# A change to a kernel

A Trainium2 kernel in Tile for eight cores. Each change is traced through the code before it is run; then its result is given, and at the end why.

## The inputs

From the reference program:

~~~python
D_MODEL = 2048
BATCH = 1
SEQ = 256
DEPTH = 1
D_A = D_MODEL
HGRN_HEAD_DIM = 128
N_HGRN_HEADS = D_A // HGRN_HEAD_DIM
D_B = D_MODEL
CONV_GROUP_DIM = 128
N_CONV_GROUPS = D_B // CONV_GROUP_DIM
CONV_WIDTH = 3
D_MIX = D_A + D_B
CHUNK = 64
PLE_DIM = 256
EPS = 1e-6
IN_SIZES = (D_A, D_A, D_A, D_A, D_A, D_B, D_B, D_B, D_B)
D_IN_TOTAL = sum(IN_SIZES)
IN_SPLITS = tuple(int(s) for s in np.cumsum(IN_SIZES)[:-1])
kernel_name = 'hymba_hgrn2_shortconv_bidir_encoder'
_drawn_inputs = setup_float32
def setup_float32(seed: int = 0) -> dict:
    key = jax.random.key(0)
    ks = jax.random.split(key, 13)
    nrm = jax.random.normal
    return {
        'x': nrm(ks[0], (BATCH, SEQ, D_MODEL), jnp.float32),
        'p': nrm(ks[1], (DEPTH, BATCH, SEQ, PLE_DIM), jnp.float32),
        'norm_w': 1.0 + 0.02 * nrm(ks[2], (DEPTH, D_MODEL), jnp.float32),
        'w_in': nrm(ks[3], (DEPTH, D_MODEL, D_IN_TOTAL), jnp.float32) * D_MODEL ** -0.5,
        'lb_theta': 0.1 * nrm(ks[4], (2, DEPTH + 1, D_A), jnp.float32),
        'hgrn_norm_w': 1.0 + 0.02 * nrm(ks[5], (DEPTH, D_A), jnp.float32),
        'conv_w': nrm(ks[6], (DEPTH, CONV_WIDTH, D_B), jnp.float32) * CONV_WIDTH ** -0.5,
        'conv_norm_w': 1.0 + 0.02 * nrm(ks[7], (DEPTH, D_B), jnp.float32),
        'w_out': nrm(ks[8], (DEPTH, D_MIX, D_MODEL), jnp.float32) * D_MIX ** -0.5,
        'w_ple': nrm(ks[9], (DEPTH, PLE_DIM, D_MODEL), jnp.float32) * PLE_DIM ** -0.5,
        'w_ple_gate': nrm(ks[10], (DEPTH, D_MODEL, D_MODEL), jnp.float32) * D_MODEL ** -0.5,
        'final_norm_w': 1.0 + 0.02 * nrm(ks[11], (D_MODEL,), jnp.float32),
    }
def setup_float32(seed=0):
    import zlib
    import numpy as np
    out = dict(_drawn_inputs(seed))
    spreads = {}
    factors = {'norm_w': 3.346,
     'lb_theta': 8.0,
     'hgrn_norm_w': 8.0,
     'conv_norm_w': 8.0,
     'final_norm_w': 2.913}
    for name, (base, spread) in spreads.items():
        noise = np.random.default_rng([zlib.crc32(name.encode()), seed]).standard_normal(out[name].shape)
        drawn = base * np.exp(spread * noise) if base else spread * noise
        out[name] = __import__('jax').numpy.asarray(drawn.astype(out[name].dtype))
    for name, factor in factors.items():
        out[name] = (out[name] * factor).astype(out[name].dtype)
    return out
def setup_inputs():
    return {k: jnp.asarray(v).astype(jnp.bfloat16) for k, v in setup_float32(0).items()}
~~~

## The kernel

This version passes the check below.

~~~python
import concourse.bass as bass
from concourse import mybir
C8 = ("core_a", "core_b", "hbm")
F32 = mybir.dt.float32
BF16 = mybir.dt.bfloat16
AF = mybir.ActivationFunctionType
OP = mybir.AluOpType
AX = mybir.AxisListType
EPS = 1e-6
D = 2048
T = 256
KT = 16
def input_shard_spec():
    return {
        "lb_theta": (None, None, C8),
        "hgrn_norm_w": (None, C8),
        "conv_w": (None, None, C8),
        "conv_norm_w": (None, C8),
        "w_out": (None, None, C8),
        "w_ple": (None, None, C8),
        "w_ple_gate": (None, None, C8),
        "final_norm_w": (C8,),
    }
def kernel(tc, ins, outs):
    nc = tc.nc
    out = outs[0]
    groups = [list(range(8))]
    from contextlib import ExitStack
    with ExitStack() as es:
        pool = es.enter_context(tc.tile_pool(name="main", bufs=1))
        psum = es.enter_context(tc.tile_pool(name="ps", bufs=3, space=bass.MemoryType.PSUM))
        psg = es.enter_context(tc.tile_pool(name="psg", bufs=5, space=bass.MemoryType.PSUM))
        def sb(shape, dt, name):
            return pool.tile(shape, dt, name=name, tag=name)
        def tg(shape, dt, name, tag, bufs=1):
            return pool.tile(shape, dt, name=name, tag=tag, bufs=bufs)
        def pp():
            return psum.tile([128, 512], F32, name="proj", tag="proj")
        def pg(dt=F32):
            n = 512 if dt == F32 else 1024
            return psg.tile([128, n], dt, name="gla", tag="gla")
        ET = mybir.EngineType
        es.enter_context(tc.manual_schedule(engines={ET.Activation, ET.DVE, ET.PE, ET.Pool}))
        Pl, Ve, Sc, PE = nc.gpsimd, nc.vector, nc.scalar, nc.tensor
        mm = PE.matmul
        wz = sb([128, 512], BF16, "wz")
        Ve.memset(wz[:], 0.0)
        ident = sb([128, 128], BF16, "ident")
        Pl.memset(ident[:], 0.0)
        Pl.affine_select(out=ident[:], in_=ident[:], compare_op=OP.not_equal, fill=1.0, base=0,
                         pattern=[[-1, 128]], channel_multiplier=1)
        identf = sb([128, 128], F32, "identf")
        Pl.memset(identf[:], 0.0)
        Pl.affine_select(out=identf[:], in_=identf[:], compare_op=OP.not_equal, fill=1.0, base=0,
                         pattern=[[-1, 128]], channel_multiplier=1)
        ones = sb([128, 128], BF16, "ones")
        Ve.memset(ones[:], 1.0)
        onesf = sb([128, 128], F32, "onesf")
        Ve.memset(onesf[:], 1.0)
        mhalf = sb([128, 4], F32, "mhalf")
        Ve.memset(mhalf[:], -0.5)
        dummy = sb([128, 4], F32, "dummy")
        x = tg([128, 2, D], BF16, "x", "x")
        xd = ins["x"][0, :, :].rearrange("(i p) c -> p i c", p=128)
        nwr = sb([16, 128], BF16, "nwr")
        def load_x(eng, qd):
            eng.dma_start(out=x[:, :, qd * 512:(qd + 1) * 512], in_=xd[:, :, qd * 512:(qd + 1) * 512])
        load_x(Sc, 0)
        Sc.dma_start(out=nwr[:], in_=ins["norm_w"][0, :].rearrange("(r c) -> r c", c=128))
        load_x(Sc, 1)
        Sc.activation(dummy[:], mhalf[:], AF.Tanh)
        NR = 8 + 6 + 2
        vecs = sb([NR, 128], BF16, "vecs")
        pid = nc.sync.partition_id()
        SECS = ["q", "v", "ff", "fb", "za", "bg", "cg", "hb", "zb"]
        w = {}
        for n, s in enumerate(["ff", "fb", "q", "v", "za", "cg", "hb", "zb", "bg"]):
            si = SECS.index(s)
            w[s] = tg([128, KT, 256], BF16, "w_" + s, "w", 9)
            np_ = 4 if n < 2 else 2
            for hf in range(np_):
                kk = KT // np_
                nc.sync.dma_start(
                    out=w[s][:, hf * kk:(hf + 1) * kk, :],
                    in_=ins["w_in"][0, hf * kk * 128:(hf + 1) * kk * 128, bass.ds(pid * 256 + si * D, 256)].rearrange(
                        "(kt p) c -> p kt c", p=128),
                )
                if n == 0 and hf < 2:
                    load_x(nc.sync, 2 + hf)
            if n == 1:
                nc.sync.dma_start(out=vecs[0:8, :], in_=ins["lb_theta"][:, :, :].rearrange("d j (h c) -> (d j h) c", c=128))
                nc.sync.dma_start(out=vecs[8:14, :], in_=ins["conv_w"][0, :, :].rearrange("j (h c) -> (j h) c", c=128))
                nc.sync.dma_start(out=vecs[14:16, :], in_=ins["conv_norm_w"][0, :].rearrange("(r c) -> r c", c=128))
                hgb = sb([128, 256], BF16, "hgb")
                nc.sync.dma_start(out=hgb[:], in_=ins["hgrn_norm_w"][0, :].unsqueeze(0).to_broadcast([128, 256]))
        p_nat = sb([128, 2, 256], BF16, "p_nat")
        nc.sync.dma_start(out=p_nat[:], in_=ins["p"][0, 0, :, :].rearrange("(i p) c -> p i c", p=128))
        wple = sb([128, 2, 256], BF16, "wple")
        nc.sync.dma_start(out=wple[:], in_=ins["w_ple"][0, :, :].rearrange("(kt p) c -> p kt c", p=128))
        wo = [tg([128, KT, 256], BF16, f"wo{b}", "w", 9) for b in range(2)]
        for qf in range(4):
            nc.sync.dma_start(
                out=wo[qf // 2][:, (qf % 2) * 8:(qf % 2 + 1) * 8, :],
                in_=ins["w_out"][0, qf * 1024:(qf + 1) * 1024, :].rearrange("(kt p) c -> p kt c", p=128))
        x_own = sb([128, 2, 256], BF16, "x_own")
        nc.sync.dma_start(out=x_own[:], in_=ins["x"][0, :, bass.ds(pid * 256, 256)].rearrange("(i p) c -> p i c", p=128))
        wg = tg([128, KT, 256], BF16, "wg", "w", 9)
        for hf in range(2):
            nc.sync.dma_start(
                out=wg[:, hf * 8:(hf + 1) * 8, :],
                in_=ins["w_ple_gate"][0, hf * 1024:(hf + 1) * 1024, :].rearrange("(kt p) c -> p kt c", p=128))
        fw = sb([128, 256], BF16, "fw")
        nc.sync.dma_start(out=fw[:], in_=ins["final_norm_w"][:].unsqueeze(0).to_broadcast([128, 256]))
        oal = [sb([128, 8, 256], BF16, f"oal{i}") for i in range(2)]
        obl = [sb([128, 8, 256], BF16, f"obl{i}") for i in range(2)]
        bsl = [sb([128, 8, 1], F32, f"bsl{i}") for i in range(2)]
        hal = [sb([128, 8, 256], BF16, "hal0")] + [sb([128, 8, 128], BF16, f"hal1{j}") for j in range(2)]
        falt = [sb([128, 2, 8, 65], F32, f"fal{i}") for i in range(2)]
        fal = [falt[i][:, n, :, :] for i in range(2) for n in range(2)]
        dsts = [d[:] for d in oal + obl + bsl + hal] + fal
        coll = es.enter_context(tc.collective(replica_groups=groups, shared_outs=dsts, sems=len(dsts)))
        slot = iter(range(len(dsts)))
        def send(dst, src):
            sem = coll.sems[next(slot)]
            inc = coll.remote_dma_broadcast_einops(dst, src, remote_sem=sem, repeat="R p f -> S p R f")
            coll.wait_inc(sem, inc, acquire=[dst])
        maskf = sb([128, 2, 128], F32, "maskf")
        Pl.memset(maskf[:], 1.0)
        Pl.affine_select(out=maskf[:, 0, :], in_=maskf[:, 0, :], compare_op=OP.is_ge, fill=0.0, base=0,
                         pattern=[[1, 128]], channel_multiplier=-1)
        Pl.affine_select(out=maskf[:, 1, :], in_=maskf[:, 1, :], compare_op=OP.is_ge, fill=0.0, base=0,
                         pattern=[[-1, 128]], channel_multiplier=1)
        mask = sb([128, 2, 128], mybir.dt.uint16, "mask")
        Pl.tensor_copy(mask[:], maskf[:])
        onesr = sb([128, T], F32, "onesr")
        Pl.memset(onesr[:], 1.0)
        A = [sb([128, 4, 128], BF16, f"A{d}") for d in range(2)]
        for d in range(2):
            Pl.memset(A[d][:], 0.0)
        vz = sb([128, 2, 2, 256], BF16, "vz")
        Pl.memset(vz[:], 0.0)
        upad = sb([128, 2, 258], F32, "upad")
        Pl.memset(upad[:], 0.0)
        def projT_into(ps, s, k0, k1):
            for k in range(k0, k1):
                for j in range(2):
                    mm(ps[:, j * 256:(j + 1) * 256], lhsT=w[s][:, k, j * 128:(j + 1) * 128],
                       rhs=xT[:, k, :], start=(k == 0 and j == 0), stop=(k == KT - 1), skip_group_check=True)
        def projT(s, hooks=()):
            ps = pp()
            hooks = dict(hooks)
            for k in range(KT):
                if k in hooks:
                    hooks[k]()
                projT_into(ps, s, k, k + 1)
            return ps[:].rearrange("p (h t) -> p h t", h=2)
        def projN(s, hooks=()):
            ps = pp()
            hooks = dict(hooks)
            for i in range(2):
                for k in range(KT):
                    if i * 8 + k // 2 in hooks and k % 2 == 0:
                        hooks[i * 8 + k // 2]()
                    mm(ps[:, i * 256:(i + 1) * 256], lhsT=xT[:, k, i * 128:(i + 1) * 128],
                       rhs=w[s][:, k, :], start=(k == 0), stop=(k == KT - 1))
            return ps
        wup = pp()
        for _ in range(6):
            mm(wup[:], lhsT=wz[:, 0:128], rhs=wz[:], start=True, stop=True)
        def columns(rows, n, name):
            pvt = pg(BF16)
            PE.transpose(pvt[:, 0:n], rows, ident[0:n, 0:n])
            t = sb([128, n], F32, name)
            Ve.tensor_copy(t[:], pvt[:, 0:n])
            return t
        nwc = columns(nwr[:, :], 16, "nwc")
        xT = sb([128, KT, T], BF16, "xT")
        ss = sb([128, 2, 4], F32, "ss")
        sqj = sb([128, 512], BF16, "sqj")
        sqk = sb([128, 512], BF16, "sqk")
        def xtr(k0, n):
            pt = pg(BF16)
            for kk in range(n):
                for i in range(2):
                    PE.transpose(pt[:, kk * 256 + i * 128: kk * 256 + (i + 1) * 128],
                                 x[:, i, (k0 + kk) * 128:(k0 + kk + 1) * 128], ident[:])
            return pt
        def evac_v(pt, k0, n):
            for kk in range(n):
                Ve.tensor_scalar(xT[:, k0 + kk, :], pt[:, kk * 256:(kk + 1) * 256], nwc[:, k0 + kk:k0 + kk + 1], None, OP.mult)
        def evac_a(pt, k0, n):
            for kk in range(n):
                Sc.activation(xT[:, k0 + kk, :], pt[:, kk * 256:(kk + 1) * 256], AF.Copy, scale=nwc[:, k0 + kk:k0 + kk + 1])
        def sq_v(qd, i):
            xs = x[:, i, qd * 512:(qd + 1) * 512]
            Ve.scalar_tensor_tensor(sqk[:], xs, 1.0, xs, OP.mult, OP.mult, accum_out=ss[:, i, qd:qd + 1])
        def sq_a(qd, i):
            Sc.activation(sqj[:], x[:, i, qd * 512:(qd + 1) * 512], AF.Square, accum_out=ss[:, i, qd:qd + 1])
        evac_v(xtr(0, 4), 0, 4)
        evac_a(xtr(4, 4), 4, 4)
        psf = pp()
        projT_into(psf, "ff", 0, 4)
        sq_v(0, 0)
        evac_v(xtr(8, 4), 8, 4)
        projT_into(psf, "ff", 4, 8)
        sq_a(0, 1)
        evac_a(xtr(12, 2), 12, 2)
        evac_v(xtr(14, 2), 14, 2)
        projT_into(psf, "ff", 8, 16)
        sq_a(1, 1)
        sq_a(2, 1)
        sq_a(3, 1)
        sq_v(1, 0)
        sq_v(2, 0)
        sq_v(3, 0)
        ms = sb([128, 2], F32, "ms")
        Ve.tensor_reduce(ms[:], ss[:], AX.X, OP.add)
        Ve.tensor_scalar(ms[:], ms[:], 1.0 / D, EPS, OP.mult, OP.add)
        rstd = sb([128, 2], F32, "rstd")
        Pl.tensor_tensor(rstd[:], ms[:], mhalf[:, 0:2], OP.pow)
        def diag(col2):
            dg = tg([128, 2, 128], F32, "dg", "dg")
            for i in range(2):
                Ve.tensor_scalar(dg[:, i, :], identf[:], col2[:, i:i + 1], None, OP.mult)
            return dg
        def bcast_mm(dg):
            ps = pg()
            mm(ps[:, 0:256], lhsT=onesf[:], rhs=dg[:].rearrange("p i t -> p (i t)"), start=True, stop=True)
            return ps
        vt = sb([128, NR], F32, "vt")
        cw = vt[:, 8:14]
        cnw = vt[:, 14:16]
        lbd = sb([128, 2, 2], F32, "lbd")
        lbt = sb([128, 2, 2], F32, "lbt")
        ka = sb([128, 2, 2], F32, "ka")
        fbias = sb([128, 2, 2], F32, "fbias")
        kneg = sb([128, 2, 2], F32, "kneg")
        cnwh = sb([128, 2], F32, "cnwh")
        def vec_cols():
            pvt = pg(BF16)
            PE.transpose(pvt[:, 0:NR], vecs[:, :], ident[0:NR, 0:NR])
            Ve.tensor_copy(vt[:], pvt[:, 0:NR])
            lbv = vt[:, 0:8].rearrange("p (d j h) -> p d j h", d=2, j=2)
            Ve.tensor_tensor(lbd[:], lbv[:, :, 0, :], lbv[:, :, 1, :], OP.subtract)
            Ve.tensor_scalar(cnwh[:], cnw, 0.5, None, OP.mult)
            Sc.activation(lbt[:], lbd[:], AF.Tanh, scale=0.5)
        rs = sb([128, 256], F32, "rs")
        rsb = rs[:].unsqueeze(1).to_broadcast([128, 2, T])
        rs2 = sb([128, 256], F32, "rs2")
        rstdh = sb([128, 2], F32, "rstdh")
        dg = diag(rstd)
        def rs_row():
            ps = bcast_mm(dg)
            Ve.tensor_copy(rs[:], ps[:, 0:256])
            Pl.tensor_tensor(rs2[:], rs[:], rs[:], OP.mult)
        def scale_rows(ps, s):
            t = tg([128, 2, T], F32, "sc_" + s, "sc", 2)
            Ve.tensor_tensor(t[:], ps, rsb, OP.mult)
            return t
        th = tg([128, 2, 2, T], F32, "th", "th")
        lf = sb([128, 2, 2, T], F32, "lf")
        km = sb([128, 2, 2, T], BF16, "km")
        def make_th(ps, d):
            t = scale_rows(ps, f"f{d}")
            Sc.activation(th[:, d, :, :], t[:], AF.Tanh, scale=0.5)
            for h in range(2):
                Pl.tensor_scalar(km[:, d, h, :], th[:, d, h, :], kneg[:, d, h:h + 1], ka[:, d, h:h + 1],
                                 OP.mult, OP.add)
        psfb = projT("fb", {8: vec_cols, 12: rs_row})
        Ve.tensor_scalar(ka[:], lbt[:], -0.25, 0.25, OP.mult, OP.add)
        Ve.tensor_scalar(fbias[:], lbt[:], 0.25, 0.75, OP.mult, OP.add)
        Ve.tensor_scalar(kneg[:], lbt[:], 0.25, -0.25, OP.mult, OP.add)
        Ve.tensor_scalar(rstdh[:], rstd[:], 0.5, None, OP.mult)
        make_th(psf[:].rearrange("p (h t) -> p h t", h=2), 0)
        make_th(psfb, 1)
        for d in range(2):
            for h in range(2):
                Sc.activation(lf[:, d, h, :], th[:, d, h, :], AF.Ln, scale=ka[:, d, h:h + 1], bias=fbias[:, d, h:h + 1])
        psq = projT("q")
        psv = projN("v")
        G = sb([128, 2, 2, T], F32, "G")
        dd = tg([128, 2, 2, 4, 64], F32, "dd", "th")
        Ep = sb([128, 2, 2, T], BF16, "Ep")
        Em = sb([128, 2, 2, T], BF16, "Em")
        qr = sb([128, 2, 2, T], BF16, "qr")
        kr = sb([128, 2, 2, T], BF16, "kr")
        rc = sb([128, 3, 4], F32, "rc")
        MID = [31, 32]
        Gc = [G[:, d, :, :].rearrange("p h (c t) -> p h c t", t=64) for d in range(2)]
        def scan(d):
            for h in range(2):
                sl = slice(None) if d == 0 else slice(None, None, -1)
                Ve.tensor_tensor_scan(G[:, d, h, sl], onesr[:], lf[:, d, h, sl], 0.0, OP.mult, OP.add)
        def mids(d):
            for h in range(2):
                Ve.tensor_tensor(dd[:, d, h, :, :], Gc[d][:, h, :, :],
                                 Gc[d][:, h, :, MID[d]:MID[d] + 1].to_broadcast([128, 4, 64]), OP.subtract)
            ddf = dd[:, d, :, :, :].rearrange("p h c t -> p (h c t)")
            Sc.activation(Em[:, d, :, :].rearrange("p h t -> p (h t)"), ddf, AF.Exp, scale=-1.0)
            Sc.activation(Ep[:, d, :, :].rearrange("p h t -> p (h t)"), ddf, AF.Exp)
        scan(0)
        mids(0)
        qt = scale_rows(psq, "q")
        qs = sb([128, 2, T], BF16, "qs")
        thq = tg([128, 2, T], F32, "thq", "thq")
        Sc.activation(thq[:], qt[:], AF.Tanh, scale=0.5)
        scan(1)
        mids(1)
        Ve.tensor_tensor(kr[:, 0, :, :], km[:, 0, :, :], Em[:, 0, :, :], OP.mult)
        Ve.scalar_tensor_tensor(qs[:], thq[:], 1.0, qt[:], OP.add, OP.mult)
        Ve.tensor_tensor(qr[:, 0, :, :], qs[:], Ep[:, 0, :, :], OP.mult)
        Ve.tensor_tensor(kr[:, 1, :, :], km[:, 1, :, :], Em[:, 1, :, :], OP.mult)
        Ve.tensor_tensor(qr[:, 1, :, :], qs[:], Ep[:, 1, :, :], OP.mult)
        vv = sb([128, 2, 256], BF16, "vv")
        for i in range(2):
            Ve.tensor_scalar(vv[:, i, :], psv[:, i * 256:(i + 1) * 256], rstd[:, i:i + 1], None, OP.mult)
        for c in range(2):
            Pl.tensor_copy(vz[c * 64:(c + 1) * 64, :, c, :], vv[c * 64:(c + 1) * 64, :, :])
        for d in range(2):
            for st in range(3):
                a, b = (st + 1, st) if d == 0 else (2 - st, 3 - st)
                Ve.tensor_tensor(rc[:, st, d * 2:d * 2 + 2], Gc[d][:, :, a, MID[d]], Gc[d][:, :, b, MID[d]], OP.subtract)
        Sc.activation(rc[:], rc[:], AF.Exp)
        kn = sb([128, 8, 128], BF16, "kn")
        S = [None, None]
        kT = [None]
        def keys():
            kT[0] = pg(BF16)
            for d in range(2):
                for h in range(2):
                    for pr in range(2):
                        ix = d * 4 + h * 2 + pr
                        PE.transpose(kT[0][:, ix * 128:(ix + 1) * 128], kr[:, d, h, pr * 128:(pr + 1) * 128], ident[:])
            Sc.copy(kn[:].rearrange("p a k -> p (a k)"), kT[0][:])
        def scores(d):
            S[d] = pg()
            for h in range(2):
                for pr in range(2):
                    ix = h * 2 + pr
                    mm(S[d][:, ix * 128:(ix + 1) * 128], lhsT=kr[:, d, h, pr * 128:(pr + 1) * 128],
                       rhs=qr[:, d, h, pr * 128:(pr + 1) * 128], start=True, stop=True)
            Sv = S[d][:].rearrange("p (a t) -> p a t", a=4)
            for r in range(4):
                c0 = (r // 2) * 64
                if d == 0:
                    a0, a1 = (c0, c0 + 64) if r % 2 == 0 else (c0 + 32, c0 + 64)
                else:
                    a0, a1 = (c0, c0 + 32) if r % 2 == 0 else (c0, c0 + 64)
                rows = slice(r * 32, (r + 1) * 32)
                Ve.copy_predicated(A[d][rows, :, a0:a1],
                                   mask[rows, d, a0:a1].unsqueeze(1).to_broadcast([32, 4, a1 - a0]),
                                   Sv[rows, :, a0:a1])
        hg4 = sb([128, 256], F32, "hg4")
        Pl.tensor_scalar(hg4[:], hgb[:], 0.25, 0.0, OP.mult, OP.add)
        def keys_scores():
            keys()
            scores(0)
            scores(1)
        psz = projN("za", {6: keys_scores})
        tz = tg([128, 512], F32, "tz", "thq")
        zw = sb([128, 2, 256], F32, "zw")
        for i in range(2):
            Sc.activation(tz[:, i * 256:(i + 1) * 256], psz[:, i * 256:(i + 1) * 256], AF.Tanh, scale=rstdh[:, i:i + 1])
        V = sb([128, 3, 4, 128], BF16, "V")
        qin = sb([128, 2, 2, 3, 64], BF16, "qin")
        kvs = [None] * 3
        op = [None]
        def kv(st):
            kvs[st] = pg()
            for dh in range(4):
                d, h = dh // 2, dh % 2
                c = st if d == 0 else 3 - st
                mm(kvs[st][:, dh * 128:(dh + 1) * 128], lhsT=kn[:, d * 4 + h * 2 + c // 2, :],
                   rhs=vz[:, c // 2, c % 2, h * 128:(h + 1) * 128], start=(dh == 0), stop=(dh == 3),
                   skip_group_check=True)
        def q_in():
            for d in range(2):
                q4 = qr[:, d, :, :].rearrange("p h (c t) -> p h c t", t=64)
                q4 = q4[:, :, 1:4, :] if d == 0 else q4[:, :, 2::-1, :]
                Ve.tensor_tensor(qin[:, d, :, :, :], q4,
                                 rc[:, :, d * 2:d * 2 + 2].rearrange("p s h -> p h s").unsqueeze(3).to_broadcast([128, 2, 3, 64]),
                                 OP.mult)
        def state(st):
            if st == 0:
                Sc.copy(V[:, 0, :, :].rearrange("p a v -> p (a v)"), kvs[0][:])
                return
            for dh in range(4):
                Ve.scalar_tensor_tensor(V[:, st, dh, :], V[:, st - 1, dh, :], rc[:, st - 1, dh:dh + 1],
                                        kvs[st][:, dh * 128:(dh + 1) * 128], OP.mult, OP.add)
        def intra():
            op[0] = pg()
            for pr in range(2):
                for h in range(2):
                    mm(op[0][:, pr * 256 + h * 128: pr * 256 + (h + 1) * 128],
                       lhsT=A[0][:, h * 2 + pr, :], rhs=vv[:, pr, h * 128:(h + 1) * 128],
                       start=(pr == 0 and h == 0), stop=False, skip_group_check=True)
        def inter(st):
            for d in range(2):
                c = st + 1 if d == 0 else 2 - st
                rows = slice((c % 2) * 64, (c % 2) * 64 + 64)
                for h in range(2):
                    mm(op[0][rows, (c // 2) * 256 + h * 128: (c // 2) * 256 + (h + 1) * 128],
                       lhsT=qin[:, d, h, st, :], rhs=V[:, st, d * 2 + h, :], start=False,
                       stop=(st == 2 and d == 1 and h == 1), skip_group_check=True)
        def h0():
            Ve.tensor_tensor(A[0][:], A[0][:], A[1][:], OP.add)
            for st in range(3):
                kv(st)
            state(0)
            q_in()
            state(1)
            state(2)
        def zw_mul():
            for i in range(2):
                Ve.scalar_tensor_tensor(zw[:, i, :], tz[:, i * 256:(i + 1) * 256], 1.0, psz[:, i * 256:(i + 1) * 256],
                                        OP.add, OP.mult)
            Pl.tensor_tensor(zw[:], zw[:], hg4[:].unsqueeze(1).to_broadcast([128, 2, 256]), OP.mult)
        def h1():
            intra()
            inter(0)
            zw_mul()
        def h2():
            inter(1)
        hss = sb([128, 4], F32, "hss")
        hrs = sb([128, 4], F32, "hrs")
        hr3 = hrs[:].rearrange("p (i h) -> p i h", h=2)
        oan = sb([128, 512], BF16, "oan")
        zwf = zw[:].rearrange("p i c -> p (i c)")
        oa = sb([128, 2, 256], BF16, "oa")
        def h3():
            inter(2)
            for a in range(4):
                Sc.activation(sqj[:, a * 128:(a + 1) * 128], op[0][:, a * 128:(a + 1) * 128], AF.Square,
                              accum_out=hss[:, a:a + 1])
            Ve.tensor_scalar(hss[:], hss[:], 1.0 / 512, EPS, OP.mult, OP.add)
            Pl.tensor_tensor(hrs[:], hss[:], mhalf[:], OP.pow)
            Pl.tensor_tensor(hr3, hr3, rstd[:].unsqueeze(2).to_broadcast([128, 2, 2]), OP.mult)
        cs = tg([128, 2, T], F32, "cs", "cs")
        pscg = projT("cg", {1: h0, 10: h1, 14: h2})
        ptp = [None]
        pT = sb([128, 512], BF16, "pT")
        ple = sb([128, 512], F32, "ple")
        def p_tr():
            ptp[0] = pg(BF16)
            for k in range(2):
                for i in range(2):
                    PE.transpose(ptp[0][:, k * 256 + i * 128:k * 256 + (i + 1) * 128], p_nat[:, i, k * 128:(k + 1) * 128], ident[:])
            Sc.copy(pT[:], ptp[0][:, 0:512])
        def oa_scale():
            for a in range(4):
                Ve.scalar_tensor_tensor(oan[:, a * 128:(a + 1) * 128], op[0][:, a * 128:(a + 1) * 128], hrs[:, a:a + 1],
                                        zwf[:, a * 128:(a + 1) * 128], OP.mult, OP.mult)
        def h4():
            h3()
            Ve.tensor_tensor(cs[:], pscg, rs2[:].unsqueeze(1).to_broadcast([128, 2, T]), OP.mult)
            oa_scale()
        def oa_tr():
            oat = [pg(BF16) for _ in range(2)]
            for i in range(2):
                for h in range(2):
                    a = i * 2 + h
                    PE.transpose(oat[i][:, h * 128:(h + 1) * 128], oan[:, a * 128:(a + 1) * 128], ident[:])
            Ve.tensor_copy(oa[:, 0, :], oat[0][:, 0:256])
            Sc.copy(oa[:, 1, :], oat[1][:, 0:256])
            send(oal[0][:], oa[:, 0, :])
            send(oal[1][:], oa[:, 1, :])
        pshb = projT("hb", {1: h4, 14: oa_tr})
        def ple_mm():
            plep = pg()
            for i in range(2):
                for k in range(2):
                    mm(plep[:, i * 256:(i + 1) * 256], lhsT=pT[:, k * 256 + i * 128:k * 256 + (i + 1) * 128],
                       rhs=wple[:, k, :], start=(k == 0), stop=(k == 1))
            Sc.mul(ple[:], plep[:], 0.5)
        pszb = projT("zb", {2: p_tr, 9: ple_mm})
        Ve.tensor_tensor(upad[:, :, 1:257], cs[:], pshb, OP.mult)
        cv = sb([128, 2, T], F32, "cv")
        for j in range(2):
            Ve.tensor_scalar(cv[:, j, :], upad[:, j, 0:256], cw[:, j:j + 1], None, OP.mult)
        for tap in range(1, 3):
            for j in range(2):
                Ve.scalar_tensor_tensor(cv[:, j, :], upad[:, j, tap:tap + 256], cw[:, 2 * tap + j:2 * tap + j + 1],
                                        cv[:, j, :], OP.mult, OP.add)
        Ve.tensor_tensor(cv[:], cv[:], rsb, OP.mult)
        cvnr = tg([128, 2, T], F32, "cvnr", "cvnr")
        for j in range(2):
            Ve.scalar_tensor_tensor(cvnr[:, j, :], cv[:, j, :], cnwh[:, j:j + 1], rs[:], OP.mult, OP.mult)
        tb = tg([128, 2, 2, 128], F32, "sc_zb", "sc", 2)
        thb = tg([128, 2, 2, 128], F32, "thb", "thq")
        zs = sb([128, 2, 2, 128], F32, "zs")
        def z_t(i):
            tk = slice(i * 128, (i + 1) * 128)
            Ve.tensor_tensor(tb[:, i, :, :], pszb[:, :, tk], rs[:, tk].unsqueeze(1).to_broadcast([128, 2, 128]), OP.mult)
            Sc.activation(thb[:, i, :, :], tb[:, i, :, :], AF.Tanh, scale=0.5)
        def z_c(i):
            tk = slice(i * 128, (i + 1) * 128)
            Ve.tensor_tensor(zs[:, i, :, :], cvnr[:, :, tk], pszb[:, :, tk], OP.mult)
        def z_f(i):
            Ve.scalar_tensor_tensor(zs[:, i, :, :], thb[:, i, :, :], 1.0, zs[:, i, :, :], OP.add, OP.mult)
        z_t(0)
        z_c(0)
        z_t(1)
        z_f(0)
        z_c(1)
        z_f(1)
        obp = sb([128, 2, 2, 128], BF16, "obp")
        yb = tg([128, 2, 2, 128], F32, "yb", "cs")
        ysq = sb([128, 2, 2, 128], BF16, "ysq")
        bsp = sb([128, 2], F32, "bsp")
        bt = sb([128, 2], F32, "bt")
        brs = sb([128, 2], F32, "brs")
        brb = sb([128, 256], F32, "brb")
        bdg = tg([128, 2, 128], F32, "bdg", "dg")
        def b_sums(i):
            bsum = pg()
            for j in range(2):
                mm(bsum[:, 0:1], lhsT=ysq[:, i, j, :], rhs=ones[:, 0:1], start=(j == 0), stop=(j == 1))
            c = slice(i, i + 1)
            Ve.tensor_copy(bsp[:, c], bsum[:, 0:1])
            send(bsl[i][:], bsp[:, c])
        def b_diag(i):
            c = slice(i, i + 1)
            Ve.tensor_reduce(bt[:, c], bsl[i][:].rearrange("p r i -> p i r"), AX.X, OP.add)
            Ve.tensor_scalar(bt[:, c], bt[:, c], 1.0 / D, EPS, OP.mult, OP.add)
            Pl.tensor_tensor(brs[:, c], bt[:, c], mhalf[:, 0:1], OP.pow)
        def b_row(i):
            Ve.tensor_scalar(bdg[:, i, :], identf[:], brs[:, i:i + 1], None, OP.mult)
            ps = pg()
            mm(ps[:, 0:128], lhsT=onesf[:], rhs=bdg[:, i, :], start=True, stop=True)
            Ve.tensor_copy(brb[:, i * 128:(i + 1) * 128], ps[:, 0:128])
        for i in range(2):
            ps = pp()
            for k in range(KT):
                if i == 1 and k == 13:
                    b_sums(0)
                for j in range(2):
                    mm(ps[:, j * 128:(j + 1) * 128], lhsT=w["bg"][:, k, j * 128:(j + 1) * 128],
                       rhs=xT[:, k, i * 128:(i + 1) * 128], start=(k == 0 and j == 0), stop=(k == KT - 1),
                       skip_group_check=True)
            psv = ps[:, 0:256].rearrange("p (j t) -> p j t", j=2)
            tk = slice(i * 128, (i + 1) * 128)
            Ve.tensor_tensor(obp[:, i, :, :], zs[:, i, :, :], psv, OP.mult)
            send(obl[i][:], obp[:, i, :, :].rearrange("p j t -> p (j t)"))
            Ve.tensor_tensor(yb[:, i, :, :], cv[:, :, tk], psv, OP.mult)
            Sc.activation(ysq[:, i, :, :], yb[:, i, :, :], AF.Square)
        PA = [None, None]
        def outA(i, hooks=()):
            hooks = dict(hooks)
            pa = PA[i] = pp()
            for j in range(2):
                mm(pa[:, j * 128:(j + 1) * 128], lhsT=x_own[:, i, j * 128:(j + 1) * 128],
                   rhs=ident[:], start=(j == 0), stop=False, skip_group_check=True)
            for k in range(KT):
                if k in hooks:
                    hooks[k]()
                for j in range(2):
                    mm(pa[:, j * 128:(j + 1) * 128], lhsT=wo[0][:, k, j * 128:(j + 1) * 128],
                       rhs=oal[i][:, k // 2, (k % 2) * 128:(k % 2 + 1) * 128], start=False,
                       stop=(j == 1 and k == KT - 1), skip_group_check=True)
        def outB(i, hooks=(), tail=lambda pb, j: None):
            hooks = dict(hooks)
            for j in range(2):
                pb = pp()
                for k in range(KT):
                    if j * 8 + k // 2 in hooks and k % 2 == 0:
                        hooks[j * 8 + k // 2]()
                    mm(pb[:, 0:128], lhsT=wo[1][:, k, j * 128:(j + 1) * 128],
                       rhs=obl[i][:, k // 2, (k % 2) * 128:(k % 2 + 1) * 128],
                       start=(k == 0), stop=(k == KT - 1))
                tail(pb, j)
        hpay = [sb([128, 2, 128], BF16, f"hpay{i}") for i in range(2)]
        hTf = sb([128, 2, 2, 128], F32, "hTf")
        hp = sb([128, 2, 256], F32, "hp")
        def h_add(i, pb, j):
            jl = slice(j * 128, (j + 1) * 128)
            Ve.tensor_tensor(hTf[:, i, j, :], pb[:, 0:128], brb[:, i * 128:(i + 1) * 128], OP.mult)
            Ve.tensor_tensor(hpay[i][:, j, :], hTf[:, i, j, :], PA[i][:, jl], OP.add)
            if i == 1:
                send(hal[1 + j][:], hpay[1][:, j, :])
            elif j == 1:
                send(hal[0][:], hpay[0][:].rearrange("p j t -> p (j t)"))
        def h_nat(i):
            hnp = pg(BF16)
            for j in range(2):
                PE.transpose(hnp[:, j * 128:(j + 1) * 128], hpay[i][:, j, :], ident[:])
            Ve.tensor_tensor(hp[:, i, :], hnp[:, 0:256], ple[:, i * 256:(i + 1) * 256], OP.add)
        def pa_hook():
            b_diag(0)
            b_sums(1)
        def pb_hook():
            b_row(0)
            b_diag(1)
        outA(0, {11: pa_hook})
        outB(0, {3: pb_hook}, lambda pb, j: h_add(0, pb, j))
        outA(1, {13: lambda: b_row(1)})
        outB(1, {3: lambda: h_nat(0)}, lambda pb, j: h_add(1, pb, j))
        pay = [sb([128, 65], F32, f"pay{i}") for i in range(4)]
        y2 = tg([128, 512], F32, "y2", "thq")
        gt = tg([128, 512], F32, "gt", "cs")
        def gate_mm(i, n):
            gp = pg()
            ks = range(KT) if i == 0 else [*range(0, KT, 2), *range(1, KT, 2)]
            for m, k in enumerate(ks):
                if i == 0:
                    lt = hal[0][:, k // 2, (k % 2) * 128:(k % 2 + 1) * 128]
                else:
                    lt = hal[1 + k % 2][:, k // 2, :]
                mm(gp[:, 0:128], lhsT=lt, rhs=wg[:, k, n * 128:(n + 1) * 128], start=(m == 0), stop=(m == KT - 1))
            sl = slice(i * 256 + n * 128, i * 256 + (n + 1) * 128)
            Sc.activation(gt[:, sl], gp[:, 0:128], AF.Tanh, scale=0.5)
        def gate_y(i, n, between=lambda: None):
            cl = slice(n * 128, (n + 1) * 128)
            sl = slice(i * 256 + n * 128, i * 256 + (n + 1) * 128)
            Ve.tensor_tensor(y2[:, sl], gt[:, sl], ple[:, sl], OP.mult)
            Ve.tensor_tensor(y2[:, sl], y2[:, sl], hp[:, i, cl], OP.add)
            between()
            Ve.tensor_tensor(pay[i * 2 + n][:, 0:64].bitcast(BF16), y2[:, sl], fw[:, cl], OP.mult)
        def gate_sq(i, n):
            sl = slice(i * 256 + n * 128, i * 256 + (n + 1) * 128)
            Sc.activation(sqj[:, sl], y2[:, sl], AF.Square, accum_out=pay[i * 2 + n][:, 64:65])
            send(fal[i * 2 + n], pay[i * 2 + n][:])
        res = tg([128, 2, 8, 256], BF16, "res", "x")
        tot = sb([128, 4], F32, "tot")
        frs = sb([128, 2], F32, "frs")
        junk = sb([128, 8], F32, "junk")
        def total0(i):
            a = 2 * i
            Ve.tensor_reduce(tot[:, a:a + 1], fal[a][:, :, 64:65].rearrange("p r i -> p i r"), AX.X, OP.add)
            Ve.tensor_scalar(tot[:, a:a + 1], tot[:, a:a + 1], 1.0 / D / 8, EPS / 8, OP.mult, OP.add)
        def total1(i):
            a = 2 * i + 1
            Ve.scalar_tensor_tensor(junk[:], fal[a][:, :, 64:65].rearrange("p r i -> p (r i)"), 1.0 / D,
                                    tot[:, a - 1:a].to_broadcast([128, 8]), OP.mult, OP.add, accum_out=tot[:, a:a + 1])
            Pl.tensor_tensor(frs[:, i:i + 1], tot[:, a:a + 1], mhalf[:, 0:1], OP.pow)
        def piece(i, a, b):
            return (res[:, i, a:b, :].rearrange("p r (n c) -> p r n c", n=2),
                    falt[i][:, :, a:b, 0:64].bitcast(BF16).rearrange("p n r c -> p r n c"))
        def scale_v(i, a, b):
            o, f = piece(i, a, b)
            Ve.tensor_scalar(o, f, frs[:, i:i + 1], None, OP.mult)
        def scale_a(i, a, b):
            o, f = piece(i, a, b)
            Sc.activation(o, f, AF.Copy, scale=frs[:, i:i + 1])
        def store(i, a, b, eng):
            eng.dma_start(
                out=out[0, i * 128:(i + 1) * 128, a * 256:b * 256].rearrange("p (r c) -> p r c", c=256),
                in_=res[:, i, a:b, :])
        gate_mm(0, 0)
        gate_y(0, 0)
        h_nat(1)
        gate_mm(0, 1)
        gate_sq(0, 0)
        gate_y(0, 1)
        gate_mm(1, 0)
        gate_sq(0, 1)
        gate_y(1, 0)
        gate_mm(1, 1)
        gate_sq(1, 0)
        total0(0)
        gate_y(1, 1, lambda: total1(0))
        gate_sq(1, 1)
        scale_a(0, 5, 8)
        scale_v(0, 0, 3)
        store(0, 0, 3, nc.sync)
        scale_v(0, 3, 5)
        store(0, 3, 5, nc.sync)
        store(0, 5, 8, nc.sync)
        total0(1)
        total1(1)
        scale_v(1, 0, 2)
        store(1, 0, 2, nc.sync)
        scale_a(1, 6, 8)
        scale_v(1, 2, 6)
        store(1, 2, 6, nc.sync)
        store(1, 6, 8, Sc)
~~~

## The check

Each version is built for the chip and then run in the instruction-level simulator with its race detector on. The run must end, and the outputs must be finite and agree with the reference within bounds. A version can fail by a data race, a semaphore race, a deadlock, NaN or inf, wrong values, a read of memory that it has not written, or a refusal by the build. The simulator fills memory that was never written with NaN and refuses most reads of bytes that still belong to an earlier tile. Tile gives a tile its slot at its first write; tiles of one tag take their slots in the order in which the code first writes them, while other ready work may be reordered; a deadlock over slots is found when the kernel is built.

## Change 1, to the kernel above

~~~diff
--- before.py
+++ after.py
@@ -137,8 +137,6 @@
         A = [sb([128, 4, 128], BF16, f"A{d}") for d in range(2)]
         for d in range(2):
             Pl.memset(A[d][:], 0.0)
-        vz = sb([128, 2, 2, 256], BF16, "vz")
-        Pl.memset(vz[:], 0.0)
         upad = sb([128, 2, 258], F32, "upad")
         Pl.memset(upad[:], 0.0)
         def projT_into(ps, s, k0, k1):
@@ -314,8 +312,6 @@
         vv = sb([128, 2, 256], BF16, "vv")
         for i in range(2):
             Ve.tensor_scalar(vv[:, i, :], psv[:, i * 256:(i + 1) * 256], rstd[:, i:i + 1], None, OP.mult)
-        for c in range(2):
-            Pl.tensor_copy(vz[c * 64:(c + 1) * 64, :, c, :], vv[c * 64:(c + 1) * 64, :, :])
         for d in range(2):
             for st in range(3):
                 a, b = (st + 1, st) if d == 0 else (2 - st, 3 - st)
@@ -367,11 +363,13 @@
         op = [None]
         def kv(st):
             kvs[st] = pg()
-            for dh in range(4):
-                d, h = dh // 2, dh % 2
+            for hd in range(4):
+                h, d = hd // 2, hd % 2
+                dh = d * 2 + h
                 c = st if d == 0 else 3 - st
-                mm(kvs[st][:, dh * 128:(dh + 1) * 128], lhsT=kn[:, d * 4 + h * 2 + c // 2, :],
-                   rhs=vz[:, c // 2, c % 2, h * 128:(h + 1) * 128], start=(dh == 0), stop=(dh == 3),
+                rows = slice((c % 2) * 64, (c % 2) * 64 + 64)
+                mm(kvs[st][:, dh * 128:(dh + 1) * 128], lhsT=kn[rows, d * 4 + h * 2 + c // 2, :],
+                   rhs=vv[rows, c // 2, h * 128:(h + 1) * 128], start=(hd == 0), stop=(hd == 3),
                    skip_group_check=True)
         def q_in():
             for d in range(2):
@@ -395,10 +393,10 @@
                        lhsT=A[0][:, h * 2 + pr, :], rhs=vv[:, pr, h * 128:(h + 1) * 128],
                        start=(pr == 0 and h == 0), stop=False, skip_group_check=True)
         def inter(st):
-            for d in range(2):
-                c = st + 1 if d == 0 else 2 - st
-                rows = slice((c % 2) * 64, (c % 2) * 64 + 64)
-                for h in range(2):
+            for h in range(2):
+                for d in range(2):
+                    c = st + 1 if d == 0 else 2 - st
+                    rows = slice((c % 2) * 64, (c % 2) * 64 + 64)
                     mm(op[0][rows, (c // 2) * 256 + h * 128: (c // 2) * 256 + (h + 1) * 128],
                        lhsT=qin[:, d, h, st, :], rhs=V[:, st, d * 2 + h, :], start=False,
                        stop=(st == 2 and d == 1 and h == 1), skip_group_check=True)
~~~

### Trace

1. Hunks in order.
 - Hunk 1 removes the tile `vz` (128 partitions, 2·2·256 bf16 = 2048 bytes each) and its Pool memset.
 - Hunk 2 removes the two Pool copies from `vv` into `vz`.
 - Hunk 3, `kv(st)`: the loop order becomes h outer, d inner. `lhsT` becomes `kn[rows, ...]` and `rhs` becomes `vv[rows, c // 2, ...]`, with 64 partitions instead of 128. `start` and `stop` follow `hd`. The PSUM tile `kvs[st]` keeps the tag "gla".
 - Hunk 4, `inter(st)`: the loops swap to h outer, d inner. Operands, flags and output slices are as before.

2. Hunks 1 and 2: does anything still name `vz`? Its printed uses were the memset, the two copies and the `rhs` in `kv`. All are gone, and no wait is written by hand for it. SBUF shrinks by 2 KiB per partition. The Pool queue loses three instructions, and the later ones there (`hg4`, the `zw` product, the `hrs` power) took nothing from them.

3. Hunk 3, who writes the new operand? `Ve.tensor_scalar(vv[:, i, :], psv[...], rstd[...])` runs for i = 0, 1 and fills all 128 partitions and both halves. It is traced before `h0` calls `kv`. `intra` already read `vv`, so the tile is alive there. The name `psv` is rebound only later, in the bg loop. No unwritten byte is read.

4. Hunk 3, values. `kn` block `d*4 + h*2 + pr` holds tokens on partitions and key channels on columns. Chunk c lies in pair c//2, on partitions (c%2)*64 to (c%2)*64+63. Before, `vz[:, c//2, c%2, :]` was `vv` on those 64 partitions and zero on the other 64, so a 128-row contraction gave the sum over chunk c. Now the contraction covers only these 64 rows, and the dropped products were zeros.
 - st=0: d=0 gives c=0, rows 0:64, pair 0; d=1 gives c=3, rows 64:128, pair 1.
 - st=1: d=0 gives c=1, rows 64:128, pair 0; d=1 gives c=2, rows 0:64, pair 1.
 - st=2: d=0 gives c=2, rows 0:64, pair 1; d=1 gives c=1, rows 64:128, pair 0.
 The output column is still `dh * 128` with dh = d*2+h, so `state` reads the same layout. The numbers agree if all writes land.

5. Hunk 3, operand legality. Both operands start on the same partition, 0 or 64, which are allowed row positions. The output is 128 partitions by 128 fp32 columns, inside one 2 KiB bank. bf16 inputs with fp32 output are legal. No refusal follows from these slices.

6. Hunk 3, accumulation bits. The order of dh is 0, 2, 1, 3. The first has `start=True`, which clears the bank's bits over all four quadrants, since 128 output partitions are written. The other three have `start=False` and hit columns 256:384, 128:256 and 384:512, whose bits are clear, so they overwrite. In program order the result is right, with one group per bank.

7. Hunk 3, does program order suffice between these four matmuls? Formerly each used all 128 rows of the array. Consecutive ones shared every row group and so could not run beside each other. Now follow st=0:
 - hd=0: h=0, d=0, rows 0:64, columns 0:128 of bank `kvs[0]`.
 - hd=1: h=0, d=1, rows 64:128, columns 256:384 of the same bank.
 - hd=2: h=1, d=0, rows 0:64, columns 128:256.
 - hd=3: h=1, d=1, rows 64:128, columns 384:512.
 Each neighbouring pair uses disjoint row groups. The Trainium skill's tensor-engine page says matmuls in different row groups overlap, starting about 4 ns apart, because a weight load for a non-conflicting row group is pulled ahead. One of these matmuls streams 128 columns, roughly 53 ns warm, so the overlap is nearly full.

8. Do the overlapping matmuls write one bank and one quadrant? Both outputs are `kvs[st][:, ...]`, that is partitions 0 to 127, all four quadrants, in one bank. Disjoint columns do not help. The Trainium skill's PSUM page states that different row tiles may not access the same bank at the same time, that software must synchronise them, and that two TensorE writes from different row tiles of one tiling mode into one bank × quadrant raise the collision error (measured at 4 or more fp32 columns per matmul). Here it is 128 columns.

9. Does anything order the pair? The code has no wait between the four `mm` calls; they are consecutive on one engine. Tile's bank tracking leaves two TensorE instructions to queue order only, which covers everything except writes from different row tiles into one bank. That exception is exactly this case: the two row tiles share the PSUM tile `kvs[st]` instead of each having its own. Matmuls ending in program order does not separate their write streams, which run together. The suspicion stands.

10. Other trips. st=1 goes rows 64, 0, 64, 0 and st=2 goes rows 0, 64, 0, 64, each into its own bank from `pg()`. The conflict repeats three times in each call. At the boundaries between calls the banks differ: `kv(0)` ends on rows 64:128 and `kv(1)` starts on rows 64:128, while `kv(1)` ends on rows 0:64 and `kv(2)` starts on rows 0:64. Those are harmless.

11. Hunk 4, `inter`. `lhsT=qin[:, d, h, st, :]` has 128 rows and 64 columns, so the tiles differ only by column. For st=0, d=0 is c=1, partitions 64:128, columns h*128 on; d=1 is c=2, partitions 0:64, columns 256+h*128 on. Different column tiles may write one bank on disjoint partitions at the same time. `start=False` adds onto bits that `intra` set over all 512 columns. The `stop` still falls on h=1, d=1, the last trip of st=2. Each output region gets one addition per st, so the swap changes no sum.

12. Slots. The "gla" tag still takes the same tiles in the same order, and `V`, `rc` and `qin` are untouched. No new cycle of waits appears.

13. Weighing. Values, bounds, coverage and flags hold. What remains is step 8: row tiles 0:64 and 64:128 write one bank's four quadrants back to back with nothing between, in the first pair of `kv(0)`. It does not depend on the schedule, since the four matmuls are neighbours on a manually ordered queue. The forecast is an unordered PSUM bank conflict inside TensorE, reported as a data race. The doubt left is whether the simulator's detector models row tiles.

Verdict before the run: it fails with a data race (chance of passing: 24 in 100).

### Result

The version failed with a data race.

~~~text
concourse.bass_interp.WorkerRaceCondition: Worker process crashed during simulation: 1 (exit code 1), 2 (exit code 1), 3 (exit code 1), 4 (exit code 1), 5 (exit code 1), 6 (exit code 1), 7 (exit code 1), 8 (exit code 1)
Worker 1 raised bass_rust.PsumBankConflict: PSUM bank conflict (core 0): PE WRITE(gla_591) and the earlier PE WRITE(gla_591) both use PSUM bank 7, partitions 0-31, and nothing orders them: the earlier instruction is PE instruction #439 and engine PE is only synchronized with PE instructions through #377. PSUM collision: two Tensor Engine matmuls from different row tiles (stationary operands at SBUF partitions 0 and 64, tiling mode 64x128) write the same PSUM bank quadrant (partitions 0-127 and 0-127) without ordering. The PE array runs different row tiles of one tiling mode concurrently; on tr [cut]
Prior Instruction I-592 :  PE Matmult out=[dt.float32@gla_591_set:[[512, 128], [1, 128]]] in=[dt.bfloat16@vv_502_set:[[512, 64], [1, 128]], dt.bfloat16@kn_512_set:[[1024, 64], [1, 128]]] start_tensor_calc=True stop_tensor_calc=False tile_size=(64, 128) tile_position=(0, 0) ldweights=False  layer=timed_kernel
Current Instruction I-593 :  PE Matmult out=[dt.float32@gla_591_set+256:[[512, 128], [1, 128]]] in=[dt.bfloat16@vv_502_set+33024:[[512, 64], [1, 128]], dt.bfloat16@kn_512_set+66176:[[1024, 64], [1, 128]]] start_tensor_calc=False stop_tensor_calc=False tile_size=(64, 128) tile_position=(64, 0) ldweights=False  layer=timed_kernel
Prior Instruction Traceback:
File "kernel.py", line 437, in kernel
pscg = projT("cg", {1: h0, 10: h1, 14: h2})
File "kernel.py", line 152, in projT
hooks[k]()
File "kernel.py", line 406, in h0
kv(st)
File "kernel.py", line 371, in kv
mm(kvs[st][:, dh * 128:
~~~

## Trying a fix

Steps 8 and 9 found this fault. The message's first pair, I-592 and I-593, is hd=0 and hd=1 of `kv(0)`: stationary partitions 0 and 64, both writing bank 7 through `gla_591`. Each direction has one row tile per step, so `kvs[st]` needs one PSUM tile per direction.

~~~diff
--- before.py
+++ after.py
@@ -363,12 +363,11 @@
         op = [None]
         def kv(st):
-            kvs[st] = pg()
+            kvs[st] = [pg(), pg()]
             for hd in range(4):
                 h, d = hd // 2, hd % 2
-                dh = d * 2 + h
                 c = st if d == 0 else 3 - st
                 rows = slice((c % 2) * 64, (c % 2) * 64 + 64)
-                mm(kvs[st][:, dh * 128:(dh + 1) * 128], lhsT=kn[rows, d * 4 + h * 2 + c // 2, :],
-                   rhs=vv[rows, c // 2, h * 128:(h + 1) * 128], start=(hd == 0), stop=(hd == 3),
+                mm(kvs[st][d][:, h * 128:(h + 1) * 128], lhsT=kn[rows, d * 4 + h * 2 + c // 2, :],
+                   rhs=vv[rows, c // 2, h * 128:(h + 1) * 128], start=(h == 0), stop=(h == 1),
                    skip_group_check=True)
         def q_in():
@@ -381,9 +380,10 @@
         def state(st):
             if st == 0:
-                Sc.copy(V[:, 0, :, :].rearrange("p a v -> p (a v)"), kvs[0][:])
+                for d in range(2):
+                    Sc.copy(V[:, 0, d * 2:d * 2 + 2, :].rearrange("p a v -> p (a v)"), kvs[0][d][:, 0:256])
                 return
             for dh in range(4):
                 Ve.scalar_tensor_tensor(V[:, st, dh, :], V[:, st - 1, dh, :], rc[:, st - 1, dh:dh + 1],
-                                        kvs[st][:, dh * 128:(dh + 1) * 128], OP.mult, OP.add)
+                                        kvs[st][dh // 2][:, (dh % 2) * 128:(dh % 2 + 1) * 128], OP.mult, OP.add)
         def intra():
             op[0] = pg()
@@ -403,7 +403,8 @@
         def h0():
             Ve.tensor_tensor(A[0][:], A[0][:], A[1][:], OP.add)
-            for st in range(3):
-                kv(st)
+            kv(0)
+            kv(1)
             state(0)
+            kv(2)
             q_in()
             state(1)
~~~

Each bank now receives one row tile, with `start` on its first matmul. The six tiles exceed the five "gla" slots, so `state(0)` is traced before `kv(2)`: four tiles are live by then, and the sixth takes a slot whose readers come earlier. Those readers also order the reused bank's writes. The dh layout of `V` is unchanged. The remaining risk is a hidden conflict in the column tiles of `inter`. Chance of passing: 88 in 100.

The patched version passed the check.

The pass confirms the split by direction, `inter` included. It cures the fault: row tiles in neighbouring matmuls write different banks. The patched version was not run on a chip. "Each bank now receives one row tile" holds per tile: a reused slot's bank may take both row tiles in turn, ordered by reads. Given up are the one bank per step, the single copy in `state(0)`, and free issue of `kv(2)`, which may await a slot.

## Why change 1 failed

The deciding rule is in the Trainium skill's PSUM page: different row tiles of one tiling mode may not write one bank quadrant unordered, and disjoint columns do not help. The passing kernel was protected by `vz`: its zeros let every `kv` matmul contract all 128 rows, a single row tile.

A chip would be harmed: that page measured error 1004 at 4 or more columns. This kernel on a chip: not run.

The trace in hindsight. The forecast was right, by the right cause. Steps 7 to 9 decided it, and the named pair is the one given in step 13.

Step 11 is false in "Each output region gets one addition per st": there are eight regions (four chunks, two heads) and each `st` issues four matmuls, so four regions are written, chunks 1 and 2 for st=0 and st=1, chunks 3 and 0 for st=2. No region is written twice within one `st`, so the swap still changes no sum.

The doubt in step 13, whether the detector models row tiles, is settled: it does. The patched version keeps the 64-row operands and the new order in `inter`, and passes.

To carry over. When a change slices matmul operands to fewer partitions so that matmuls start at different SBUF row positions, check that matmuls from different row tiles of one tiling mode do not write the same PSUM bank quadrant without a wait or an explicit drain between them; disjoint columns and program order do not make it safe.
